# A change to a kernel

A Trainium2 kernel in Tile for eight cores. Each change is traced through the code before it is run; then its result is given, and at the end why.

## The inputs

From the reference program:

~~~python
D_MODEL = 1024
BATCH = 1
SEQ = 1024
DEPTH = 1
CTX_LEN = 256
GRID_W = 64
D_MIX = D_MODEL
D_ATTN = D_MIX // 2
D_CONV = D_MIX - D_ATTN
HEAD_DIM = 64
N_Q_HEADS = D_ATTN // HEAD_DIM
N_KV_HEADS = 2
GROUP = N_Q_HEADS // N_KV_HEADS
ROPE_AXIS_DIM = HEAD_DIM // 2
ROPE_THETA = 10000.0
Q_BLOCK = 128
CONV_WIDTH = 31
CONV_PAD = (CONV_WIDTH - 1) // 2
EPS = 1e-6
Q_LO, Q_HI = 0, D_ATTN
K_LO, K_HI = Q_HI, Q_HI + N_KV_HEADS * HEAD_DIM
V_LO, V_HI = K_HI, K_HI + N_KV_HEADS * HEAD_DIM
ZA_LO, ZA_HI = V_HI, V_HI + D_ATTN
GLU_LO, GLU_HI = ZA_HI, ZA_HI + 2 * D_CONV
ZC_LO, ZC_HI = GLU_HI, GLU_HI + D_CONV
D_IN = ZC_HI
kernel_name = "hybrid_gqa_conformer_prefix_dit_layer"
_drawn_inputs = setup_float32
def setup_float32(seed: int = 0) -> dict:
    key = jax.random.key(0)
    ks = jax.random.split(key, 20)
    nrm = jax.random.normal
    f32 = jnp.float32
    return {
        "x": nrm(ks[0], (BATCH, SEQ, D_MODEL), f32),
        "c": nrm(ks[1], (BATCH, D_MODEL), f32),
        "ctx": nrm(ks[2], (BATCH, CTX_LEN, D_MODEL), f32),
        "c_ctx": nrm(ks[3], (D_MODEL,), f32),
        "w_mod": nrm(ks[4], (DEPTH, D_MODEL, 3 * D_MODEL), f32) * D_MODEL ** -0.5,
        "b_mod": nrm(ks[5], (DEPTH, 3 * D_MODEL), f32) * 0.02,
        "norm_w": 1.0 + 0.05 * nrm(ks[6], (DEPTH, D_MODEL), f32),
        "w_in": nrm(ks[7], (DEPTH, D_MODEL, D_IN), f32) * D_MODEL ** -0.5,
        "q_norm_w": 1.0 + 0.05 * nrm(ks[8], (DEPTH, HEAD_DIM), f32),
        "k_norm_w": 1.0 + 0.05 * nrm(ks[9], (DEPTH, HEAD_DIM), f32),
        "conv_w": nrm(ks[10], (DEPTH, CONV_WIDTH, D_CONV), f32) * CONV_WIDTH ** -0.5,
        "conv_b": nrm(ks[11], (DEPTH, D_CONV), f32) * 0.02,
        "conv_ln_w": 1.0 + 0.05 * nrm(ks[12], (DEPTH, D_CONV), f32),
        "conv_ln_b": nrm(ks[13], (DEPTH, D_CONV), f32) * 0.02,
        "w_pw": nrm(ks[14], (DEPTH, D_CONV, D_CONV), f32) * D_CONV ** -0.5,
        "b_pw": nrm(ks[15], (DEPTH, D_CONV), f32) * 0.02,
        "w_out": nrm(ks[16], (DEPTH, D_MIX, D_MODEL), f32) * D_MIX ** -0.5,
    }
def setup_float32(seed=0):
    import zlib
    import numpy as np
    out = dict(_drawn_inputs(seed))
    spreads = {}
    factors = {'ctx': 6.54,
     'b_mod': 3.93,
     'norm_w': 3.327,
     'q_norm_w': 8.0,
     'k_norm_w': 8.0,
     'conv_b': 8.0,
     'conv_ln_w': 4.802,
     'conv_ln_b': 8.0,
     'b_pw': 8.0}
    for name, (base, spread) in spreads.items():
        noise = np.random.default_rng([zlib.crc32(name.encode()), seed]).standard_normal(out[name].shape)
        drawn = base * np.exp(spread * noise) if base else spread * noise
        out[name] = __import__('jax').numpy.asarray(drawn.astype(out[name].dtype))
    for name, factor in factors.items():
        out[name] = (out[name] * factor).astype(out[name].dtype)
    return out
def setup_inputs():
    return {k: jnp.asarray(v).astype(jnp.bfloat16) for k, v in setup_float32(0).items()}
~~~

## The kernel

This version passes the check below.

~~~python
import numpy as np
from concourse import bass, mybir
from concourse.libnrt import PhysicalAddress, get_dma_mask_from_physical, logical_to_physical_core_id
F32 = mybir.dt.float32
BF = mybir.dt.bfloat16
H = mybir.dt.float16
ACT = mybir.ActivationFunctionType
ALU = mybir.AluOpType
AX = mybir.AxisListType
GROUPS = [list(range(8))]
CORES = ("core_a", "core_b", "hbm")
def input_shard_spec():
    return {
        "w_mod": (None, None, CORES),
        "b_mod": (None, CORES),
        "ctx": (None, CORES, None),
        "conv_w": (None, None, CORES),
        "conv_b": (None, CORES),
    }
def rope_tables():
    tok = np.arange(1024)
    freqs = (np.float32(10000.0) ** (-np.arange(0, 32, 2, dtype=np.float32) / np.float32(32))).astype(np.float32)
    ang_r = (tok // 64).astype(np.float32)[:, None] * freqs[None]
    ang_c = (tok % 64).astype(np.float32)[:, None] * freqs[None]
    cr, sr, cc, sc = np.cos(ang_r), np.sin(ang_r), np.cos(ang_c), np.sin(ang_c)
    a = np.concatenate([cr, cr, cc, cc], axis=1)
    b = np.concatenate([sr, -sr, sc, -sc], axis=1)
    return np.ascontiguousarray(np.concatenate([a, b], axis=1).astype(np.float32))
def kernel(tc, ins, outs):
    ET = mybir.EngineType
    with tc.manual_schedule(engines={ET.PE, ET.Activation, ET.DVE, ET.Pool, ET.SP}):
        kernel(tc, ins, outs)
def kernel(tc, ins, outs):
    nc = tc.nc
    out = outs[0][0]
    x = ins["x"][0]
    ctx = ins["ctx"][0]
    w_in = ins["w_in"][0]
    V, P, S, TE = nc.vector, nc.gpsimd, nc.scalar, nc.tensor
    rope_d = nc.inline_tensor(rope_tables(), name="rope_tab")
    def after(inst, dep, why):
        tc.add_manual_dep(inst.ins, dep.ins.name, mybir.DependencyInfo(mybir.DependencyClass.Sync, mybir.DependencyReason.DATA), reason=why)
    with tc.sbuf_pool(name="sb", bufs=1) as sb, tc.psum_pool(name="ps", bufs=1) as ps, \
            tc.sbuf_pool(name="work", bufs=1) as wk:
        T = lambda shape, dt, name: sb.tile(shape, dt, name=name)
        def bank(tag, bufs, name, dt=F32):
            return ps.tile([128, 512 if dt is F32 else 1024], dt, name=name, tag=tag, bufs=bufs)
        G = lambda name, dt=F32: bank("g", 2, name, dt)
        O = lambda name, dt=F32: bank("o", 2, name, dt)
        SB = lambda name, dt=F32: bank("s", 4, name, dt)
        modg = T([16, 384], F32, "modg")
        kTm = T([65, 2, 8, 128], H, "kTm")
        kTc = T([65, 2, 2, 8, 16], H, "kTc")
        kS = T([128, 2, 1024], H, "kS")
        kSc = T([128, 2, 2, 8, 16], H, "kSc")
        vaug = T([128, 10, 2, 65], BF, "vaug")
        every = T([128, 8, 1024], BF, "every")
        ubuf = T([128, 1056], H, "ubuf")
        yrecv = T([128, 8, 64], H, "yrecv")
        V.memset(vaug[:, :, :, 64:65], 1.0)
        for k in range(2):
            V.memset(ubuf[64 * k:64 * k + 64, 0:15 - k], 0.0)
            V.memset(ubuf[64 * k:64 * k + 64, 1039 - k:1056], 0.0)
        with tc.collective(replica_groups=GROUPS, sems=8,
                           shared_outs=[modg[:], kTm[:], kTc[:], kS[64:128], kSc[64:128], vaug[:], every[:], ubuf[:], yrecv[:]]) as cc:
            s_mod, s_kv, s_u, s_y, *s_o = cc.sems
            c2 = T([128, 2, 8], BF, "c2")
            nc.sync.dma_start(out=c2[:, 0, :], in_=ins["c"][0].rearrange("(p k) -> p k", k=8))
            S.dma_start(out=c2[:, 1, :], in_=ins["c_ctx"][:].rearrange("(p k) -> p k", k=8))
            pid = nc.sync.partition_id()
            xa = T([128, 1024], BF, "xa")
            xb = T([32, 1024], BF, "xb")
            S.dma_start(out=xb[:], in_=ctx)
            nc.sync.dma_start(out=xa[:], in_=x[bass.ds(pid * 128, 128), :])
            wmod = T([128, 8, 384], BF, "wmod")
            wm = ins["w_mod"][0].rearrange("(p k) c -> p k c", k=8)
            nc.sync.dma_start(out=wmod[:, 0:4], in_=wm[:, 0:4])
            nc.sync.dma_start(out=wmod[:, 4:8], in_=wm[:, 4:8])
            bmod = T([1, 384], BF, "bmod")
            S.dma_start(out=bmod[:], in_=ins["b_mod"][:, :])
            def load_w(name, lo, hi, split=None):
                t = T([128, 8, hi - lo], BF, name)
                r = []
                for a, b in ([(lo, hi)] if split is None else [(lo, lo + split), (lo + split, hi)]):
                    r.append(nc.sync.dma_start(out=t[:, :, a - lo:b - lo], in_=w_in[:, a:b].rearrange("(k p) c -> p k c", p=128)))
                return t, r
            w_kv, _ = load_w("w_kv", 512, 768)
            rope = T([128, 128], F32, "rope")
            nc.sync.dma_start(out=rope[:], in_=rope_d[bass.ds(pid * 128, 128), :])
            warm = T([128, 512], BF, "warm")
            V.memset(warm[:], 0.0)
            cwr = T([16, 128], BF, "cwr")
            V.memset(cwr[:], 0.0)
            cwf = ins["conv_w"][0].flatten()
            P.dma_start(out=cwr[0:15, :], in_=cwf[0:1920].rearrange("(t f) -> t f", f=128))
            P.dma_start(out=cwr[15:16, 0:64], in_=cwf[1920:1984].unsqueeze(0))
            smr = T([20, 128], BF, "smr")
            P.dma_start(out=smr[0:8, :], in_=ins["norm_w"][0].rearrange("(j p) -> j p", p=128))
            ident = T([128, 128], BF, "ident")
            P.memset(ident[:], 1.0)
            P.affine_select(out=ident[:], in_=ident[:], compare_op=ALU.is_equal, fill=0.0, base=0, pattern=[[-1, 128]], channel_multiplier=1)
            qkw = T([128, 2, 64], BF, "qkw")
            P.dma_start(out=smr[8:12, :], in_=ins["b_pw"][0].rearrange("(j p) -> j p", p=128))
            P.dma_start(out=smr[12:16, :], in_=ins["conv_ln_w"][0].rearrange("(j p) -> j p", p=128))
            P.dma_start(out=smr[16:20, :], in_=ins["conv_ln_b"][0].rearrange("(j p) -> j p", p=128))
            P.dma_start(out=qkw[:, 0, :], in_=ins["q_norm_w"][:, :].to_broadcast([128, 64]))
            P.dma_start(out=qkw[:, 1, :], in_=ins["k_norm_w"][:, :].to_broadcast([128, 64]))
            cbr = T([1, 64], BF, "cbr")
            P.dma_start(out=cbr[:], in_=ins["conv_b"][:, :])
            def spin(n, w=512):
                warm_ps = G("warm_ps")
                for _ in range(n):
                    TE.matmul(warm_ps[:, 0:w], lhsT=warm[:, 0:128], rhs=warm[:, 0:w], start=True, stop=True)
            spin(10)
            tick = T([128, 2], F32, "tick")
            V.memset(tick[:], 0.0)
            S.activation(tick[0:1, 0:1], tick[0:1, 0:1], ACT.Tanh)
            nhalf = T([128, 16], F32, "nhalf")
            V.memset(nhalf[:], -0.5)
            ones_r = T([1, 128], BF, "ones_r")
            V.memset(ones_r[:], 1.0)
            ssq = T([128, 2], F32, "ssq")
            V.memset(ssq[:], 1.0)
            ksum = T([128, 4], F32, "ksum")
            V.memset(ksum[:], 64.0)
            ktm = T([65, 2, 128], H, "ktm")
            ktc = T([65, 2, 2, 16], H, "ktc")
            V.memset(ktm[64:65], 1.0)
            V.memset(ktc[64:65], 1.0)
            identh = T([128, 128], H, "identh")
            V.tensor_copy(identh[:], ident[:])
            idf = T([16, 16], F32, "idf")
            V.tensor_copy(idf[:], ident[0:16, 0:16])
            ct = T([128, 16], F32, "ct")
            sc = T([128, 2, 8], H, "sc")
            c2f = c2[:].rearrange("p v k -> p (v k)")
            S.activation(ct[:], c2f, ACT.Tanh, scale=0.5)
            V.tensor_scalar(ct[:], ct[:], 0.5, 0.5, ALU.mult, ALU.add)
            V.tensor_tensor(sc[:].rearrange("p v k -> p (v k)"), ct[:], c2f, ALU.mult)
            mod_ps = G("mod_ps")
            for k in range(8):
                TE.matmul(mod_ps[0:2, 0:384], lhsT=sc[:, :, k], rhs=wmod[:, k, :], start=(k == 0), stop=False)
            TE.matmul(mod_ps[0:2, 0:384], lhsT=ones_r[:, 0:2], rhs=bmod[:], start=False, stop=True)
            modr = T([2, 384], F32, "modr")
            spin(3)
            xsa = T([128, 1024], BF, "xsa")
            xsb = T([32, 1024], BF, "xsb")
            S.activation(xsa[:], xa[:], ACT.Square, scale=1.0 / 32, accum_out=ssq[:, 0:1])
            S.activation(xsb[:], xb[:], ACT.Square, scale=1.0 / 32, accum_out=ssq[0:32, 1:2])
            mod_done = V.tensor_copy(modr[:], mod_ps[0:2, 0:384])
            inc = cc.remote_dma_broadcast_einops(modg[:], modr[:], remote_sem=s_mod, repeat="R p f -> S (R p) f")
            cc.wait_inc(s_mod, inc, acquire=[modg[:]])
            sent = P.memset(tick[:, 1:2], 0.0)
            V.tensor_scalar(ssq[:], ssq[:], 1e-6, None, ALU.add)
            rst = T([128, 2], F32, "rst")
            P.tensor_tensor(rst[:], ssq[:], nhalf[:, 0:2], ALU.pow)
            dra = T([128, 128], H, "dra")
            drb = T([32, 32], H, "drb")
            V.tensor_scalar(dra[:], ident[:], rst[:, 0:1], None, ALU.mult)
            V.tensor_scalar(drb[:], ident[0:32, 0:32], rst[0:32, 1:2], None, ALU.mult)
            spin(2)
            xts = [SB("xt_ps"), SB("xt_ps"), SB("xc_ps")]
            for j in range(8):
                TE.matmul(xts[j // 4][:, (j % 4) * 128:(j % 4) * 128 + 128], lhsT=xa[:, j * 128:(j + 1) * 128], rhs=dra[:], start=True, stop=True)
            for j in range(8):
                TE.matmul(xts[2][:, j * 32:(j + 1) * 32], lhsT=xb[:, j * 128:(j + 1) * 128], rhs=drb[:], start=True, stop=True)
            cw_ps = G("cw_ps", BF)
            TE.transpose(cw_ps[:, 0:16], cwr[:], ident[0:16, 0:16])
            TE.transpose(cw_ps[:, 128:148], smr[:], ident[0:20, 0:20])
            smv = T([128, 20], F32, "smv")
            cw = T([128, 16], F32, "cw")
            V.tensor_scalar(cw[:], cw_ps[:, 0:16], 0.5, None, ALU.mult)
            V.tensor_copy(smv[:, 0:12], cw_ps[:, 128:140])
            V.tensor_scalar(smv[:, 12:20], cw_ps[:, 140:148], 0.5, None, ALU.mult)
            spin(2)
            w_q, r = load_w("w_q", 0, 512, 256)
            after(r[1], sent, "load order")
            w_a, r = load_w("w_a", 1280, 1792)
            w_g, r = load_w("w_g", 1792, 2304)
            tabs = T([128, 4, 64], H, "tabs")
            for i in range(2):
                P.tensor_tensor(tabs[:, 2 * i:2 * i + 2, :], rope[:, 0:128].rearrange("p (a d) -> p a d", a=2), qkw[:, i, :].unsqueeze(1).to_broadcast([128, 2, 64]), ALU.mult)
            P.tensor_scalar(tabs[:, 0:2, :], tabs[:, 0:2, :], 0.125, None, ALU.mult)
            idn = T([128, 64], H, "idn")
            P.tensor_tensor(idn[:], ident[:, 0:64], ident[:, 64:128], ALU.add)
            dg = T([128, 16, 64], H, "dg")
            P.tensor_tensor(dg[:], idn[:].unsqueeze(1).to_broadcast([128, 16, 64]), cw[:].unsqueeze(2).to_broadcast([128, 16, 64]), ALU.mult)
            md_ps = G("md_ps")
            for b in range(3):
                TE.transpose(md_ps[:, b * 16:(b + 1) * 16], modg[:, b * 128:(b + 1) * 128], idf[:])
            spin(4)
            mcol = T([128, 2, 8, 3], F32, "mcol")
            V.tensor_copy(mcol[:], md_ps[:, 0:48].rearrange("p (b r v) -> p v r b", b=3, r=8))
            mc = mcol[:].rearrange("p v r b -> p v (r b)")
            g = T([128, 2, 8], F32, "g")
            V.scalar_tensor_tensor(g[:], mc[:, :, 8:16], 1.0, smv[:, 0:8].unsqueeze(1).to_broadcast([128, 2, 8]), ALU.add, ALU.mult)
            uT = T([128, 8, 160], H, "uT")
            xm = lambda j: xts[j // 4][:, (j % 4) * 128:(j % 4) * 128 + 128]
            for j in range(8):
                if j < 4:
                    V.tensor_scalar(uT[:, j, 0:128], xm(j), g[:, 0, j:j + 1], mc[:, 0, j:j + 1], ALU.mult, ALU.add)
                else:
                    S.activation(uT[:, j, 0:128], xm(j), ACT.Identity, scale=g[:, 0, j:j + 1], bias=mc[:, 0, j:j + 1])
            uc = T([128, 8, 32], F32, "uc")
            V.tensor_tensor(uc[:], xts[2][:, 0:256].rearrange("p (j t) -> p j t", j=8), g[:, 1, :].unsqueeze(2).to_broadcast([128, 8, 32]), ALU.mult)
            V.tensor_tensor(uT[:, :, 128:160], uc[:], mc[:, 1, 0:8].unsqueeze(2).to_broadcast([128, 8, 32]), ALU.add)
            modh = T([16, 384], H, "modh")
            S.copy(modh[:], modg[:])
            gate = T([128, 1024], F32, "gate")
            def gate_rows():
                for half, parts in enumerate((((5, 128, 256, 0), (6, 0, 256, 256)), ((6, 256, 128, 0), (7, 0, 384, 128)))):
                    gt_ps = O("gt_ps")
                    for r, lo, n, at in parts:
                        TE.matmul(gt_ps[:, at:at + n], lhsT=identh[0:16, 2 * r:2 * r + 1].to_broadcast([16, 128]), rhs=modh[:, lo:lo + n], start=True, stop=True)
                    S.copy(gate[:, half * 512:half * 512 + 512], gt_ps[:])
            kv_ps = O("kv_ps")
            kc_ps = O("kc_ps")
            vc_ps = SB("vc_ps")
            for n, j in enumerate((0, 4, 1, 5, 2, 6, 3, 7)):
                TE.matmul(kv_ps[:, 0:256], lhsT=uT[:, j, 0:128], rhs=w_kv[:, j, :], start=(n == 0), stop=(n == 7))
            for j in range(8):
                TE.matmul(kc_ps[0:32, 0:128], lhsT=uT[:, j, 128:160], rhs=w_kv[:, j, 0:128], start=(j == 0), stop=(j == 7))
                TE.matmul(vc_ps[32:64, 0:128], lhsT=uT[:, j, 128:160], rhs=w_kv[:, j, 128:256], start=(j == 0), stop=(j == 7))
            q_ps = SB("q_ps")
            for j in range(8):
                TE.matmul(q_ps[:], lhsT=uT[:, j, 0:128], rhs=w_q[:, j, :], start=(j == 0), stop=(j == 7))
            hv = lambda t: t.rearrange("p h (a s e) -> p (h a) s e", a=2, s=2)
            def rope_sum(src, heads, which, name, mid=None):
                ab = wk.tile([128, 2, heads, 64], F32, name=name + "_ab")
                for a in range(2):
                    V.tensor_tensor(ab[:, a], src, tabs[:, 2 * which + a, :].unsqueeze(1).to_broadcast([128, heads, 64]), ALU.mult)
                if mid:
                    mid()
                s = wk.tile([128, heads, 64], F32, name=name + "_s")
                for half in range(2):
                    V.tensor_tensor(hv(s[:])[:, :, half, :], hv(ab[:, 0])[:, :, half, :], hv(ab[:, 1])[:, :, 1 - half, :], ALU.add)
                return s
            bc = lambda ap, n: ap.unsqueeze(2).to_broadcast([ap.shape[0], n, 64])
            kms = kv_ps[:, 0:128].rearrange("p (h d) -> p h d", d=64)
            kcs = kc_ps[0:32, 0:128].rearrange("p (h d) -> p h d", d=64)
            sqk = T([128, 2, 64], F32, "sqk")
            sqc = T([32, 2, 64], F32, "sqc")
            for h in range(2):
                S.activation(sqk[:, h], kms[:, h], ACT.Square, scale=0.125, accum_out=ksum[:, h:h + 1])
            for h in range(2):
                S.activation(sqc[:, h], kcs[:, h], ACT.Square, scale=0.125, accum_out=ksum[0:32, 2 + h:3 + h])
            V.tensor_scalar(ksum[:], ksum[:], 1e-6, None, ALU.add)
            kr = T([128, 4], F32, "kr")
            P.tensor_tensor(kr[:], ksum[:], nhalf[:, 0:4], ALU.pow)
            vm = T([128, 2, 64], BF, "vm")
            S.copy(vm[:], kv_ps[:, 128:256].rearrange("p (i d) -> p i d", i=2))
            vc = T([32, 2, 64], BF, "vc")
            S.copy(vc[:], vc_ps[32:64, 0:128].rearrange("p (i d) -> p i d", i=2))
            ks = rope_sum(kms, 2, 1, "k")
            kct = T([32, 2, 64], F32, "kct")
            V.tensor_tensor(kct[:], kcs, qkw[0:32, 1, :].unsqueeze(1).to_broadcast([32, 2, 64]), ALU.mult)
            kn = T([128, 2, 64], H, "kn")
            V.tensor_tensor(kn[:], ks[:], bc(kr[:, 0:2], 2), ALU.mult)
            kcn = T([32, 2, 64], H, "kcn")
            V.tensor_tensor(kcn[:], kct[:], bc(kr[0:32, 2:4], 2), ALU.mult)
            qv = q_ps[:].rearrange("p (h d) -> p h d", d=64)
            sqq = T([128, 64], F32, "sqq")
            qs_ = T([128, 8], F32, "qsum")
            qh = T([128, 8, 64], H, "qh")
            for kv in range(2):
                for h in range(4 * kv, 4 * kv + 4):
                    S.activation(sqq[:], qv[:, h], ACT.Square, scale=0.125, accum_out=qs_[:, h:h + 1])
                S.copy(qh[:, 4 * kv:4 * kv + 4], qv[:, 4 * kv:4 * kv + 4])
            kt_ps = SB("kt_ps", H)
            for i in range(2):
                TE.transpose(kt_ps[0:64, i * 128:(i + 1) * 128], kn[:, i, :], identh[:])
                TE.transpose(kt_ps[0:64, 256 + i * 32:256 + (i + 1) * 32], kcn[:, i, :], identh[0:32, 0:32])
            k_done = V.tensor_copy(ktm[0:64], kt_ps[0:64, 0:256].rearrange("p (i t) -> p i t", i=2))
            V.tensor_copy(ktc[0:64], kt_ps[0:64, 256:320].rearrange("p (i t e) -> p i t e", i=2, t=2))
            inc = cc.remote_dma_broadcast_einops(vaug[:, 0:8, :, 0:64], vm[:], remote_sem=s_kv, repeat="R p i d -> S p R i d")
            for t in range(2):
                inc += cc.remote_dma_broadcast_einops(vaug[:, 8 + t, :, 0:64], vc[16 * t:16 * t + 16], remote_sem=s_kv, repeat="R p i d -> S (R p) i d")
            inc += cc.remote_dma_broadcast_einops(kTm[:], ktm[:], remote_sem=s_kv, repeat="R d a b -> S d a R b")
            inc += cc.remote_dma_broadcast_einops(kTc[:], ktc[:], remote_sem=s_kv, repeat="R d a t b -> S d a t R b")
            inc += cc.remote_dma_broadcast_einops(kS[64:128].rearrange("p i (r b) -> p i r b", r=8), ktm[0:64], remote_sem=s_kv, repeat="R d a b -> S d a R b")
            inc += cc.remote_dma_broadcast_einops(kSc[64:128], ktc[0:64], remote_sem=s_kv, repeat="R d a t b -> S d a t R b")
            cc.wait_inc(s_kv, inc, acquire=[kTm[:], kTc[:], kS[64:128], kSc[64:128], vaug[:]])
            ksent = P.memset(tick[:, 1:2], 0.0)
            w_zc, r = load_w("w_zc", 2304, 2816)
            after(r[0], ksent, "load order")
            w_za, r = load_w("w_za", 768, 1280)
            V.tensor_scalar(qs_[:, 0:4], qs_[:, 0:4], 1e-6, None, ALU.add)
            V.tensor_scalar(qs_[:, 4:8], qs_[:, 4:8], 1e-6, None, ALU.add)
            qr = T([128, 8], F32, "qr")
            P.tensor_tensor(qr[:, 0:4], qs_[:, 0:4], nhalf[:, 0:4], ALU.pow)
            P.tensor_tensor(qr[:, 4:8], qs_[:, 4:8], nhalf[:, 0:4], ALU.pow)
            a_ps, g_ps = G("a_ps"), G("g_ps")
            for j in range(8):
                TE.matmul(a_ps[:], lhsT=uT[:, j, 0:128], rhs=w_a[:, j, :], start=(j == 0), stop=(j == 7))
            qn = T([128, 8, 64], H, "qn")
            qS = T([128, 4, 128], H, "qS")
            qT = T([65, 4, 2, 128], H, "qT")
            def q_half(kv):
                hs = slice(4 * kv, 4 * kv + 4)
                ab = wk.tile([128, 2, 4, 64], H, name="q_ab", bufs=2)
                V.tensor_tensor(ab[:], qh[:, hs].unsqueeze(1).to_broadcast([128, 2, 4, 64]), tabs[:, 0:2].unsqueeze(2).to_broadcast([128, 2, 4, 64]), ALU.mult)
                sm = wk.tile([128, 4, 64], H, name="q_s", bufs=2)
                for half in range(2):
                    V.tensor_tensor(hv(sm[:])[:, :, half, :], hv(ab[:, 0])[:, :, half, :], hv(ab[:, 1])[:, :, 1 - half, :], ALU.add)
                V.tensor_tensor(qn[:, hs], sm[:], bc(qr[:, hs], 4), ALU.mult)
            qts = []
            def q_tr(kv):
                qt_ps = SB("qt_ps", H)
                for p in range(2):
                    h = 4 * kv + 2 * p
                    TE.transpose(qt_ps[:, p * 128:(p + 1) * 128], qn[:, h:h + 2, :].rearrange("p h d -> p (h d)"), identh[:])
                qts.append(qt_ps[:, 0:256].rearrange("p (h t) -> p h t", h=2))
            def q_evac(kv):
                ps_ = slice(2 * kv, 2 * kv + 2)
                S.copy(qT[0:64, ps_, 0, :], qts[kv][0:64])
                S.copy(qT[0:64, ps_, 1, :], qts[kv][64:128])
            q_half(0)
            q_half(1)
            for j in range(8):
                TE.matmul(g_ps[:], lhsT=uT[:, j, 0:128], rhs=w_g[:, j, :], start=(j == 0), stop=(j == 7))
                if j == 4:
                    q_tr(0)
            q_tr(1)
            V.tensor_copy(qS[:, 0:2], qts[0])
            V.tensor_copy(qS[:, 2:4], qts[1])
            th = wk.tile([128, 512], BF, name="th")
            S.activation(th[:], g_ps[:], ACT.Tanh, scale=0.5)
            q_evac(0)
            ug = T([128, 512], H, "ug")
            us = T([64, 8, 128], H, "us")
            def glu_out():
                V.scalar_tensor_tensor(ug[:], th[:], 1.0, a_ps[:], ALU.add, ALU.mult)
            w_pw = T([128, 4, 512], BF, "w_pw")
            w_o = T([128, 8, 1024], BF, "w_o")
            wov = ins["w_out"][0].rearrange("(k p) c -> p k c", p=128)
            def glu_send():
                ut_ps = G("ut_ps", H)
                for r in range(8):
                    TE.transpose(ut_ps[0:64, r * 128:(r + 1) * 128], ug[:, r * 64:(r + 1) * 64], identh[:])
                S.copy(us[:].rearrange("p r t -> p (r t)"), ut_ps[0:64, :])
                inc = 0
                for k in range(2):
                    dst = ubuf[64 * k:64 * k + 64, 15 - k:1039 - k].rearrange("p (r t) -> p r t", r=8)
                    inc += cc.remote_dma_broadcast_einops(dst, us[:], remote_sem=s_u, rearrange="R P S F -> S P R F")
                cc.wait_inc(s_u, inc, acquire=[ubuf[:]])
                usent = P.memset(tick[:, 1:2], 0.0)
                d = nc.sync.dma_start(out=w_pw[:], in_=ins["w_pw"][0].rearrange("(k p) c -> p k c", p=128))
                after(d, usent, "load order")
                nc.sync.dma_start(out=w_o[:, 0:4], in_=wov[:, 0:4])
            zc_l = []
            def zc_mm(b):
                if b == 0:
                    zc_l.append(G("zc_ps"))
                for j in range(8):
                    TE.matmul(zc_l[0][:, b * 128:(b + 1) * 128], lhsT=w_zc[:, j, b * 128:(b + 1) * 128], rhs=uT[:, j, 0:128], start=(j == 0), stop=(j == 7))
            cv_l = []
            def conv(lo, hi):
                if lo == 0:
                    cv_l.append(G("cv_ps"))
                    TE.matmul(cv_l[0][:], lhsT=ones_r[:], rhs=cbr[:].unsqueeze(1).to_broadcast([1, 8, 64]), start=True, stop=False, skip_group_check=True)
                cv_ps = cv_l[0]
                for b in range(lo, hi):
                    for i in range(16):
                        TE.matmul(cv_ps[:, b * 64:(b + 1) * 64], lhsT=ubuf[:, 2 * i + b * 128:2 * i + b * 128 + 128], rhs=dg[:, i, :],
                                  start=False, stop=(i == 15), skip_group_check=True)
            ysend = T([128, 8, 64], H, "ysend")
            def conv_out():
                S.copy(ysend[:].rearrange("p b c -> p (b c)"), cv_l[0][:])
                inc = cc.remote_dma_broadcast_einops(yrecv[:], ysend[:], remote_sem=s_y, rearrange="R P S F -> S P R F")
                cc.wait_inc(s_y, inc, acquire=[yrecv[:]])
                ysent = P.memset(tick[:, 1:2], 0.0)
                d = nc.sync.dma_start(out=w_o[:, 4:8], in_=wov[:, 4:8])
                after(d, ysent, "load order")
            def silu_gate(z_ps, zg, name):
                t = wk.tile([128, 512], BF, name=name + "_t")
                S.activation(t[:], z_ps[:], ACT.Tanh, scale=0.5)
                h = wk.tile([128, 512], BF, name=name + "_h")
                S.activation(h[:], z_ps[:], ACT.Copy, scale=0.5)
                P.tensor_tensor(t[:], t[:], h[:], ALU.mult)
                P.tensor_tensor(zg, t[:], h[:], ALU.add)
            kTmf = kTm[:].rearrange("d i r t -> d i (r t)")
            kTcf = kTc[:].rearrange("d i t r e -> d i (t r e)")
            kScf = kSc[:].rearrange("d i t r e -> d i (t r e)")
            mx = T([128, 8, 3], F32, "mx")
            nm = T([128, 8], H, "nm")
            def s1(kv, p, c):
                h = 4 * kv + 2 * p
                n = 512 if c < 2 else 256
                lo = (kTmf[0:64, kv, c * 512:(c + 1) * 512] if c < 2 else kTcf[0:64, kv, :])
                hi = (kS[64:128, kv, c * 512:(c + 1) * 512] if c < 2 else kScf[64:128, kv, :])
                for k, rhs in ((0, lo), (1, hi)):
                    b = SB("s1")
                    TE.matmul(b[:, 0:n], lhsT=qS[64 * k:64 * k + 64, 2 * kv + p, :], rhs=rhs, start=True, stop=True)
                    V.tensor_reduce(mx[:, h + k, c:c + 1], b[:, 0:n], AX.X, ALU.max)
            def nmax(kv):
                hs = slice(4 * kv, 4 * kv + 4)
                V.tensor_reduce(nm[:, hs], mx[:, hs, :], AX.X, ALU.max, negate=True)
            def negmax(kv):
                hs = slice(4 * kv, 4 * kv + 4)
                nm_ps = SB("nm_ps")
                for h in range(4):
                    TE.matmul(nm_ps[64:65, h * 128:(h + 1) * 128], lhsT=nm[:, 4 * kv + h:4 * kv + h + 1], rhs=identh[:], start=True, stop=True)
                S.copy(qT[64:65, 2 * kv:2 * kv + 2].rearrange("p a b t -> p (a b t)"), nm_ps[64:65, :])
            oes = [None, None]
            pts = {}
            def s2(kv, i):
                s = SB("s2")
                lhsT = kTmf[:, kv, i * 128:(i + 1) * 128] if i < 8 else kTcf[:, kv, (i - 8) * 128:(i - 7) * 128]
                TE.matmul(s[:], lhsT=lhsT, rhs=qT[:, 2 * kv:2 * kv + 2], start=True, stop=True)
                pT = wk.tile([128, 2, 2, 128], BF, name="pT", bufs=12)
                S.activation(pT[:].rearrange("p a b t -> p (a b t)"), s[:], ACT.Exp)
                pts[kv, i] = pT
            def pv(kv, i):
                if i == 0:
                    oes[kv] = O("oe")
                oe, pT = oes[kv], pts.pop((kv, i))
                for h in range(4):
                    TE.matmul(oe[:, h * 65:(h + 1) * 65], lhsT=pT[:, h // 2, h % 2, :], rhs=vaug[:, i, kv, :],
                              start=(i == 0 and h == 0), stop=(i == 9), skip_group_check=True)
            mixT = T([128, 8, 128], BF, "mixT")
            rz = T([128, 8], F32, "rz")
            on = T([128, 8, 64], BF, "on")
            def onorm(kv):
                hs = slice(4 * kv, 4 * kv + 4)
                oe = oes[kv][:, 0:260].rearrange("p (h d) -> p h d", d=65)
                V.reciprocal(rz[:, hs], oe[:, :, 64])
                t = wk.tile([128, 4, 64], F32, name="onm", bufs=2)
                V.tensor_tensor(t[:], oe[:, :, 0:64], bc(rz[:, hs], 4), ALU.mult)
                V.tensor_tensor(on[:, hs], t[:], zag[:, hs], ALU.mult)
            def otr(kv):
                ot_ps = SB("ot_ps", BF)
                for b in range(2):
                    h = 4 * kv + 2 * b
                    TE.transpose(ot_ps[:, b * 128:(b + 1) * 128], on[:, h:h + 2, :].rearrange("p h d -> p (h d)"), ident[:])
                (S.copy if kv == 0 else V.tensor_copy)(mixT[:, 2 * kv:2 * kv + 2, :].rearrange("p b t -> p (b t)"), ot_ps[:, 0:256])
            zag = T([128, 8, 64], BF, "zag")
            zcg = T([128, 4, 128], BF, "zcg")
            za_l = []
            def za_mm():
                za_l.append(G("za_ps"))
                for j in range(8):
                    TE.matmul(za_l[0][:], lhsT=uT[:, j, 0:128], rhs=w_za[:, j, :], start=(j == 0), stop=(j == 7))
            s1(0, 0, 0)
            glu_out()
            s1(0, 0, 1)
            glu_send()
            q_evac(1)
            s1(0, 0, 2)
            gate_rows()
            s1(0, 1, 0)
            zc_mm(0)
            zc_mm(1)
            s1(0, 1, 1)
            zc_mm(2)
            zc_mm(3)
            silu_gate(zc_l[0], zcg[:].rearrange("p b t -> p (b t)"), "zcg")
            s1(0, 1, 2)
            za_mm()
            silu_gate(za_l[0], zag[:].rearrange("p h d -> p (h d)"), "zag")
            nmax(0)
            order = [(1, p, c) for p in range(2) for c in range(3)]
            s1(*order[0])
            negmax(0)
            conv(0, 1)
            s2(0, 0)
            for n in range(1, 6):
                s1(*order[n])
                conv(n, n + 1)
                s2(0, n)
            nmax(1)
            conv(6, 7)
            pv(0, 0)
            s2(0, 6)
            conv(7, 8)
            conv_out()
            negmax(1)
            todo = [(kv, i) for kv in range(2) for i in range(10)]
            yf = yrecv[:].rearrange("p r c -> p (r c)")
            st = T([128, 6], F32, "st")
            mv = T([128, 2], F32, "mv")
            lr = T([128, 1], F32, "lr")
            yn = T([128, 512], BF, "yn")
            yv = T([128, 4, 128], BF, "yv")
            yth = T([128, 4, 128], BF, "yth")
            ys = T([128, 4, 128], BF, "ys")
            def ln_in():
                V.bn_stats(st[:], yf)
                V.bn_aggr(mv[:], st[:])
                V.tensor_scalar(mv[:, 1:2], mv[:, 1:2], 1e-6, None, ALU.add)
                P.tensor_tensor(lr[:], mv[:, 1:2], nhalf[:, 0:1], ALU.pow)
            def ln_out():
                V.tensor_scalar(yn[:], yf, mv[:, 0:1], lr[:], ALU.subtract, ALU.mult)
            def yt():
                yt_ps = G("yt_ps", BF)
                for b in range(4):
                    TE.transpose(yt_ps[:, b * 128:(b + 1) * 128], yn[:, b * 128:(b + 1) * 128], ident[:])
                for b in range(4):
                    V.tensor_scalar(yv[:, b, :], yt_ps[:, b * 128:(b + 1) * 128], smv[:, 12 + b:13 + b], smv[:, 16 + b:17 + b], ALU.mult, ALU.add)
            done = 1
            for n in range(7, 20):
                s2(*todo[n])
                upto = min(n - 1, done + 2)
                while done < upto:
                    pv(*todo[done])
                    done += 1
                    if done == 10:
                        onorm(0)
                        ln_in()
                        ln_out()
                if n == 18:
                    yt()
            S.activation(yth[:], yv[:], ACT.Tanh)
            V.scalar_tensor_tensor(ys[:], yth[:], 1.0, yv[:], ALU.add, ALU.mult)
            for n in range(done, 20):
                pv(*todo[n])
            otr(0)
            onorm(1)
            res = T([128, 1024], BF, "res")
            fps = [SB("f_ps") for _ in range(3)]
            def proj(n, ks, first=False, last=False):
                for k in ks:
                    TE.matmul(fps[n][:, 0:256], lhsT=mixT[:, k, :], rhs=w_o[:, k, n * 256:(n + 1) * 256], start=(first and k == ks[0]), stop=(last and k == ks[-1]), skip_group_check=True)
            pw_ps = G("pw_ps")
            for m in range(4):
                for k in range(4):
                    TE.matmul(pw_ps[:, m * 128:(m + 1) * 128], lhsT=w_pw[:, k, m * 128:(m + 1) * 128], rhs=ys[:, k, :], start=(k == 0), stop=(k == 3))
            for n in range(3):
                proj(n, (0, 1), first=True)
            otr(1)
            fps.append(SB("f_ps"))
            for m in range(4):
                V.scalar_tensor_tensor(mixT[:, 4 + m, :], pw_ps[:, m * 128:(m + 1) * 128], smv[:, 8 + m:9 + m], zcg[:, m, :], ALU.add, ALU.mult)
            proj(3, (0, 1), first=True)
            for n in range(4):
                proj(n, (2, 3))
            for n in range(4):
                proj(n, (4, 5, 6, 7), last=True)
            for n in range(4):
                cs = slice(n * 256, (n + 1) * 256)
                fo = wk.tile([128, 256], BF, name="fo", bufs=2)
                V.tensor_tensor(fo[:], fps[n][:, 0:256], gate[:, cs], ALU.mult)
                V.tensor_tensor(res[:, cs], fo[:], xa[:, cs], ALU.add)
            to_root(tc, nc, cc, s_o, res, every, out)
def to_root(tc, nc, cc, sems, res, every, out):
    rows = out.rearrange("(r p) f -> p r f", p=128)
    quarters = [slice(n * 256, (n + 1) * 256) for n in range(4)]
    def phys(logical, node):
        return logical_to_physical_core_id(logical, node, trn_type="TRN2")
    for arm in tc.SwitchCoreId([mybir.EngineType.Pool, mybir.EngineType.SP], n=256):
        node = arm.node_id_4
        rank = arm.logical % 8
        root = arm.logical - rank
        dst = phys(root, node)
        if rank:
            pa = PhysicalAddress.from_phys(dst, node_id=node)
            mask = get_dma_mask_from_physical(arm.pa.phys, dst)
            for sem, cs in zip(sems, quarters):
                cc.remote_dma(every[:, rank, cs], res[:, cs], remote_sem=sem, pid=pa.pnc, routing_id=pa.rid, dma_engine_mask=mask)
        else:
            inc = sum(bin(get_dma_mask_from_physical(phys(root + r, node), dst)).count("1") for r in range(1, 8))
            for sem, cs in zip(sems, quarters):
                cc.wait_inc(sem, inc, acquire=[every[:, :, cs]])
                nc.sync.dma_start(out=rows[:, 0, cs], in_=res[:, cs])
                nc.sync.dma_start(out=rows[:, 1:8, cs], in_=every[:, 1:8, cs])
~~~

## The check

Each version is built for the chip and then run in the instruction-level simulator with its race detector on. The run must end, and the outputs must be finite and agree with the reference within bounds. A version can fail by a data race, a semaphore race, a deadlock, NaN or inf, wrong values, a read of memory that it has not written, or a refusal by the build. The simulator fills memory that was never written with NaN and refuses most reads of bytes that still belong to an earlier tile. Tile gives a tile its slot at its first write; tiles of one tag take their slots in the order in which the code first writes them, while other ready work may be reordered; a deadlock over slots is found when the kernel is built.

## Change 1, to the kernel above

~~~diff
--- before.py
+++ after.py
@@ -107,8 +107,8 @@
             P.dma_start(out=qkw[:, 1, :], in_=ins["k_norm_w"][:, :].to_broadcast([128, 64]))
             cbr = T([1, 64], BF, "cbr")
             P.dma_start(out=cbr[:], in_=ins["conv_b"][:, :])
-            def spin(n, w=512):
-                warm_ps = G("warm_ps")
+            def spin(n, warm_ps=None, w=512):
+                warm_ps = warm_ps or G("warm_ps")
                 for _ in range(n):
                     TE.matmul(warm_ps[:, 0:w], lhsT=warm[:, 0:128], rhs=warm[:, 0:w], start=True, stop=True)
             spin(10)
@@ -305,27 +305,27 @@
                 V.tensor_tensor(qn[:, hs], sm[:], bc(qr[:, hs], 4), ALU.mult)
             qts = []
             def q_tr(kv):
-                qt_ps = SB("qt_ps", H)
+                if kv == 0:
+                    qts.append(O("qt_ps", H))
                 for p in range(2):
                     h = 4 * kv + 2 * p
-                    TE.transpose(qt_ps[:, p * 128:(p + 1) * 128], qn[:, h:h + 2, :].rearrange("p h d -> p (h d)"), identh[:])
-                qts.append(qt_ps[:, 0:256].rearrange("p (h t) -> p h t", h=2))
+                    TE.transpose(qts[0][:, (2 * kv + p) * 128:(2 * kv + p + 1) * 128], qn[:, h:h + 2, :].rearrange("p h d -> p (h d)"), identh[:])
+            qt = lambda kv: qts[0][:, kv * 256:(kv + 1) * 256].rearrange("p (h t) -> p h t", h=2)
             def q_evac(kv):
                 ps_ = slice(2 * kv, 2 * kv + 2)
-                S.copy(qT[0:64, ps_, 0, :], qts[kv][0:64])
-                S.copy(qT[0:64, ps_, 1, :], qts[kv][64:128])
+                S.copy(qT[0:64, ps_, 0, :], qt(kv)[0:64])
+                S.copy(qT[0:64, ps_, 1, :], qt(kv)[64:128])
             q_half(0)
             q_half(1)
             for j in range(8):
                 TE.matmul(g_ps[:], lhsT=uT[:, j, 0:128], rhs=w_g[:, j, :], start=(j == 0), stop=(j == 7))
                 if j == 4:
                     q_tr(0)
+            V.tensor_copy(qS[:, 0:2], qt(0))
             q_tr(1)
-            V.tensor_copy(qS[:, 0:2], qts[0])
-            V.tensor_copy(qS[:, 2:4], qts[1])
+            V.tensor_copy(qS[:, 2:4], qt(1))
             th = wk.tile([128, 512], BF, name="th")
             S.activation(th[:], g_ps[:], ACT.Tanh, scale=0.5)
-            q_evac(0)
             ug = T([128, 512], H, "ug")
             us = T([64, 8, 128], H, "us")
             def glu_out():
@@ -440,37 +440,44 @@
                 za_l.append(G("za_ps"))
                 for j in range(8):
                     TE.matmul(za_l[0][:], lhsT=uT[:, j, 0:128], rhs=w_za[:, j, :], start=(j == 0), stop=(j == 7))
-            s1(0, 0, 0)
+            pairs = [(kv, p, c) for kv in range(2) for p in range(2) for c in range(3)]
+            pr = lambda n: s1(*pairs[n])
+            wa = O("warm_ps")
+            pr(0)
             glu_out()
-            s1(0, 0, 1)
+            pr(1)
+            spin(3, wa)
+            pr(2)
+            spin(2, wa)
             glu_send()
+            q_evac(0)
             q_evac(1)
-            s1(0, 0, 2)
-            gate_rows()
-            s1(0, 1, 0)
+            spin(2, wa)
+            pr(3)
             zc_mm(0)
+            pr(4)
             zc_mm(1)
-            s1(0, 1, 1)
             zc_mm(2)
+            pr(5)
             zc_mm(3)
             silu_gate(zc_l[0], zcg[:].rearrange("p b t -> p (b t)"), "zcg")
-            s1(0, 1, 2)
+            nmax(0)
+            gate_rows()
+            pr(6)
             za_mm()
             silu_gate(za_l[0], zag[:].rearrange("p h d -> p (h d)"), "zag")
-            nmax(0)
-            order = [(1, p, c) for p in range(2) for c in range(3)]
-            s1(*order[0])
+            pr(7)
             negmax(0)
-            conv(0, 1)
+            conv(0, 2)
             s2(0, 0)
-            for n in range(1, 6):
-                s1(*order[n])
-                conv(n, n + 1)
+            pr(8)
+            conv(2, 4)
+            s2(0, 1)
+            for n in range(2, 5):
+                pr(7 + n)
+                conv(2 + n, 3 + n)
                 s2(0, n)
             nmax(1)
-            conv(6, 7)
-            pv(0, 0)
-            s2(0, 6)
             conv(7, 8)
             conv_out()
             negmax(1)
@@ -496,18 +503,18 @@
                     TE.transpose(yt_ps[:, b * 128:(b + 1) * 128], yn[:, b * 128:(b + 1) * 128], ident[:])
                 for b in range(4):
                     V.tensor_scalar(yv[:, b, :], yt_ps[:, b * 128:(b + 1) * 128], smv[:, 12 + b:13 + b], smv[:, 16 + b:17 + b], ALU.mult, ALU.add)
-            done = 1
-            for n in range(7, 20):
+            done = 0
+            for n in range(5, 20):
                 s2(*todo[n])
                 upto = min(n - 1, done + 2)
                 while done < upto:
                     pv(*todo[done])
                     done += 1
                     if done == 10:
-                        onorm(0)
                         ln_in()
                         ln_out()
-                if n == 18:
+                        onorm(0)
+                if n == 16:
                     yt()
             S.activation(yth[:], yv[:], ACT.Tanh)
             V.scalar_tensor_tensor(ys[:], yth[:], 1.0, yv[:], ALU.add, ALU.mult)
@@ -520,16 +527,18 @@
             def proj(n, ks, first=False, last=False):
                 for k in ks:
                     TE.matmul(fps[n][:, 0:256], lhsT=mixT[:, k, :], rhs=w_o[:, k, n * 256:(n + 1) * 256], start=(first and k == ks[0]), stop=(last and k == ks[-1]), skip_group_check=True)
-            pw_ps = G("pw_ps")
+            pws = []
             for m in range(4):
+                if m % 2 == 0:
+                    pws.append(G("pw_ps"))
                 for k in range(4):
-                    TE.matmul(pw_ps[:, m * 128:(m + 1) * 128], lhsT=w_pw[:, k, m * 128:(m + 1) * 128], rhs=ys[:, k, :], start=(k == 0), stop=(k == 3))
+                    TE.matmul(pws[-1][:, (m % 2) * 128:(m % 2) * 128 + 128], lhsT=w_pw[:, k, m * 128:(m + 1) * 128], rhs=ys[:, k, :], start=(k == 0), stop=(k == 3))
             for n in range(3):
                 proj(n, (0, 1), first=True)
             otr(1)
             fps.append(SB("f_ps"))
             for m in range(4):
-                V.scalar_tensor_tensor(mixT[:, 4 + m, :], pw_ps[:, m * 128:(m + 1) * 128], smv[:, 8 + m:9 + m], zcg[:, m, :], ALU.add, ALU.mult)
+                V.scalar_tensor_tensor(mixT[:, 4 + m, :], pws[m // 2][:, (m % 2) * 128:(m % 2) * 128 + 128], smv[:, 8 + m:9 + m], zcg[:, m, :], ALU.add, ALU.mult)
             proj(3, (0, 1), first=True)
             for n in range(4):
                 proj(n, (2, 3))
~~~

### Trace

**Step 1. The diff, hunk by hunk.**
- `spin` gains `warm_ps=None` ahead of `w`. Without a tile it takes one of tag `g`, as before.
- `q_tr`: two `qt_ps` tiles of tag `s` become one float16 tile of tag `o`, columns 0:512. `qt(kv)` slices it. The `qS` copies move apart, and `q_evac(0)` moves down.
- Score section: `pairs`/`pr` replace the explicit calls and `order`. `wa` (tag `o`) takes spins. `gate_rows`, `nmax(0)`, `conv` and `s2` move, and the early `pv(0, 0)` and `s2(0, 6)` go.
- Drain loop: `done = 0`, `range(5, 20)`, `onorm(0)` after the layer norm, `yt()` at 16.
- `pw_ps` becomes two tiles of tag `g`.

**Step 2. `spin`.** Printed calls are `spin(10)`, `spin(3)`, `spin(2)`, `spin(4)`: none passes `w` positionally, so the new second parameter catches nothing. In `warm_ps or G("warm_ps")` the operand is a tile object or None. A plain object is true. How the tile class answers truth is not printed, and nothing shown makes it false or raising. If false it would take a `g` tile, which is considered again in step 4.

**Step 3. Columns of `qt_ps`.** `O("qt_ps", H)` gives [128, 1024] float16, 2 KiB, one bank. `q_tr(0)` writes columns 0:128 and 128:256, and `q_tr(1)` writes 256:384 and 384:512. `qt(0)` reads 0:256 and `qt(1)` reads 256:512, each written in full. Could the second transposes harm the first half? The Trainium skill's PSUM page says a transpose of 2-byte elements never accumulates and clears only the bank's bits, not its data; with unit step and even runs starting on a 4-byte boundary each element lands at its own address. Runs of 128 that start at columns 0, 128, 256 and 384 satisfy that, so the first half stays.

**Step 4. Slots of tag `o`, two of them.** First writes in order: `kv_ps`, `kc_ps`, `qt_ps`, `wa`, `gt_ps`, `gt_ps`, `oe`, `oe`.
- `qt_ps` follows `kv_ps`, whose readers are the squares, `vm` and `rope_sum`, all in the code before `q_tr(0)`.
- `wa` follows `kc_ps`, whose readers `sqc` and `kct` are earlier too.
- The first `gt_ps` needs `qt_ps` or `wa` free: the last readers of `qt_ps` are `q_evac(1)` and `V.tensor_copy(qS[:, 2:4], qt(1))`, both before `gate_rows()`.
- The second needs the other of the two free as well: the last `spin(2, wa)` stands before `pr(3)`.
- `oe` 0 and 1 need the two `S.copy(gate...)` instructions, well before.
No release lies behind its successor in the code. In the false-tile case of step 2, extra `g` tiles would also be transient and unread: `a_ps` and `g_ps` have their readers `th` and `glu_out` before the first spin.

**Step 5. Bank conflict in `qt_ps`.** The order in the code is transposes 0, DVE copy of `qt(0)`, transposes 1, DVE copy of `qt(1)`, then ACT copies of both halves after `glu_send()`. DVE and ACT reads and PE writes meet in one bank, and the Trainium skill counts even read against read from two engines as a collision. All go through one tile, and Tile serializes any same-bank pair of two engines within a tensor. PE's `q_tr(1)` thus waits for the first DVE copy, which needs only `q_tr(0)`; `q_half(1)` was issued to DVE ahead of that copy. No ring forms there.

**Step 6. Moved reads of `qT` and `qS`.** `s1` reads `qS`: `pr(0)` to `pr(5)` have kv 0 and 1 half each: the list runs kv, p, c, so 0–5 are kv 0 and 6–11 are kv 1. Both `qS` copies precede `pr(0)`. `qT[0:64]` is written by both `q_evac` calls before `s2(0, 0)`. Row 64 for kv 0 comes from `negmax(0)`, after `nmax(0)`, which follows `pr(5)`: all `mx[:, 0:4, 0:3]` are present.

**Step 7. Trips of the score section.** `pr` calls: 0,1,2,3,4,5,6,7,8, then `7 + n` for n = 2,3,4 gives 9,10,11. Twelve in all; `nmax(1)` follows 11. Conv: (0,2), (2,4), then (4,5), (5,6), (6,7), and (7,8): eight blocks, each once, and the bias matmul with `start=True` occurs only at lo 0. `zc_mm` runs 0 to 3 with its first call allocating. `s2` done so far: 0 to 4.

**Step 8. Tag `g`.** Late order: `a_ps`, `g_ps`, `ut_ps`, `zc_ps`, `za_ps`, `cv_ps`, `yt_ps`, `pw_ps`, `pw_ps`. `ut_ps` needs `glu_out`; `zc_ps` needs `th` and the earlier readers; `za_ps` needs `us`; `cv_ps` needs the two ACT reads of `zc_ps`; `yt_ps` needs the za reads; the first `pw_ps` needs `conv_out`, the second the `yv` reads. Those `yv` reads precede `ys`, which the projection consumes anyway. No wait points backwards.

**Step 9. Tag `s`, four slots.** Each `s1` tile is freed by a DVE reduce, each `s2` by an ACT exp, `nm_ps` by an ACT copy. Could PE at `pr(8)` wait on a tile whose reader waits on PE further on? The preceding users are `pr(6)`/`pr(7)` reduces, `nm_ps` copy and `s2(0, 0)` exp; each needs only PE work already issued. `ot_ps` and `f_ps` keep their order, with three `f_ps` plus one `ot_ps` filling four until the evacuation of `otr(1)`.

**Step 10. Drain loop.** n = 5: `s2`, upto = min(4, 2) = 2, `pv` 0,1. n = 6: upto 4. n = 7: upto 6. n = 8: min(7, 8) = 7; thereafter done = n − 1. At n = 11 done reaches 10, so `ln_in`, `ln_out`, `onorm(0)` run once. n = 19 leaves done = 18, and the tail does 18 and 19. Live `pT` tiles peak at 6 of 12. `todo[10]` first reads row 64 of kv 1, written by `negmax(1)` earlier.

**Step 11. Layer norm before `onorm(0)`.** DVE now waits for `yrecv` first. Does any core's conv send need `onorm(0)`? `conv_out()` stands before the loop and depends on `cv_l[0]` only. `otr(0)` reads `on` after the loop. `yt()` at 16 follows `ln_out` at 11. The cross-core wait closes.

**Step 12. `pws`.** m = 0,1 use tile 0 columns 0:128, 128:256; m = 2,3 tile 1 likewise. The reader uses `pws[m // 2]` and `(m % 2) * 128`, matching. Groups within a bank are sequential, each with start and stop.

**Step 13. Remote waits.** No `wait_inc` or increment changed; `glu_send`, `conv_out` and their `after` edges are intact, merely placed among other calls.

**Step 14. Weighing.** No fault was met. The riskiest new access is the shared `qt_ps` bank, written by PE between DVE and ACT reads; the single tile `qts.append(O("qt_ps", H))` puts all of them under one dependency record, and disjoint column slices keep the data. The residual doubt is slot order under reordering and the truth of a tile. The forecast is a pass.

Verdict before the run: it passes the check (chance of passing: 86 in 100).

### Result

The version passed the check.

## Why change 1 passed

A near version deadlocked:

~~~text
concourse.bass_interp.DeadlockException: Deadlock detected!
Tile warm_ps_467 (needed by I-468, InstMatmult from kernel.py::113) is waiting for a slot of tag 'o' of pool 'ps' (bufs=2); all of that tag's slots are held by qt_ps_429, qt_ps_435.
If the tiles on a line above must be live at the same time, raise bufs= for their tag or give some of them another tag.
Core 0, ins I-469, InstMatmult from kernel.py::113 deadlocked waiting for instruction I-468, InstMatmult from kernel.py::113 to start in instruction I-469
Core 0, ins I-470, InstMatmult from kernel.py::113 deadlocked waiting for instruction I-469, InstMatmult from kernel.py::113 to start in instruction I-470
[cut]
~~~

From that version to this one:

~~~diff
--- before.py
+++ after.py
@@ -108,6 +108,6 @@
             cbr = T([1, 64], BF, "cbr")
             P.dma_start(out=cbr[:], in_=ins["conv_b"][:, :])
-            def spin(n, w=512, where=G):
-                warm_ps = where("warm_ps")
+            def spin(n, warm_ps=None, w=512):
+                warm_ps = warm_ps or G("warm_ps")
                 for _ in range(n):
                     TE.matmul(warm_ps[:, 0:w], lhsT=warm[:, 0:128], rhs=warm[:, 0:w], start=True, stop=True)
@@ -306,13 +306,14 @@
             qts = []
             def q_tr(kv):
-                qt_ps = O("qt_ps", H)
+                if kv == 0:
+                    qts.append(O("qt_ps", H))
                 for p in range(2):
                     h = 4 * kv + 2 * p
-                    TE.transpose(qt_ps[:, p * 128:(p + 1) * 128], qn[:, h:h + 2, :].rearrange("p h d -> p (h d)"), identh[:])
-                qts.append(qt_ps[:, 0:256].rearrange("p (h t) -> p h t", h=2))
+                    TE.transpose(qts[0][:, (2 * kv + p) * 128:(2 * kv + p + 1) * 128], qn[:, h:h + 2, :].rearrange("p h d -> p (h d)"), identh[:])
+            qt = lambda kv: qts[0][:, kv * 256:(kv + 1) * 256].rearrange("p (h t) -> p h t", h=2)
             def q_evac(kv):
                 ps_ = slice(2 * kv, 2 * kv + 2)
-                S.copy(qT[0:64, ps_, 0, :], qts[kv][0:64])
-                S.copy(qT[0:64, ps_, 1, :], qts[kv][64:128])
+                S.copy(qT[0:64, ps_, 0, :], qt(kv)[0:64])
+                S.copy(qT[0:64, ps_, 1, :], qt(kv)[64:128])
             q_half(0)
             q_half(1)
@@ -321,7 +322,7 @@
                 if j == 4:
                     q_tr(0)
+            V.tensor_copy(qS[:, 0:2], qt(0))
             q_tr(1)
-            V.tensor_copy(qS[:, 0:2], qts[0])
-            V.tensor_copy(qS[:, 2:4], qts[1])
+            V.tensor_copy(qS[:, 2:4], qt(1))
             th = wk.tile([128, 512], BF, name="th")
             S.activation(th[:], g_ps[:], ACT.Tanh, scale=0.5)
@@ -442,14 +443,15 @@
             pairs = [(kv, p, c) for kv in range(2) for p in range(2) for c in range(3)]
             pr = lambda n: s1(*pairs[n])
+            wa = O("warm_ps")
             pr(0)
             glu_out()
             pr(1)
-            spin(3, where=O)
+            spin(3, wa)
             pr(2)
-            spin(2, where=O)
+            spin(2, wa)
             glu_send()
             q_evac(0)
             q_evac(1)
-            spin(2, where=O)
+            spin(2, wa)
             pr(3)
             zc_mm(0)
~~~

Tag `o` has two slots, and the change adds two users to it: `qt_ps` and the warm-up tile. The place most easily broken is the spins, which are issued while `qt_ps` still waits for its ACT reads in `q_evac`.

In the near version `q_tr` did `qt_ps = O("qt_ps", H)` on each call, so two `qt_ps` tiles filled both slots. `spin(3, where=O)` then asked for a third before `q_evac(0)` and `q_evac(1)`. The message says so: `warm_ps_467` waits for a slot of tag `o`, "held by qt_ps_429, qt_ps_435". The likely ring: PE stops at that matmul, `glu_send`'s transposes stand behind it on PE, and ACT's `S.copy(us...)`, ahead of the `q_evac` copies, waits for those transposes.

Here `if kv == 0: qts.append(O("qt_ps", H))` puts both halves in one bank, 512 float16 columns, and `wa = O("warm_ps")` is taken once and passed to all three spins. `wa` gets the other slot, left by `kv_ps` or `kc_ps`, whose readers need nothing from the spins. The first `gt_ps` comes after both `q_evac` calls. The deciding rule, two slots and no reuse before the last reader, comes from the code and the message.

On a chip. No chip run of this version is shown, and a pass in the simulator leaves that open.

The trace in hindsight. The forecast was right. Step 4 decided it: it lists `qt_ps` on `kv_ps`'s slot, `wa` on `kc_ps`'s and `gt_ps` after both `q_evac` calls, and the pass agrees.

Step 6 is false in "`pr(0)` to `pr(5)` have kv 0 and 1 half each": `pairs` runs kv outermost, so all six are kv 0, as the rest of that sentence says. The conclusion stands on the corrected count.

The result settles the slot-order doubt of step 14.

To carry over. When PSUM tiles move to a tag with few slots, list that tag's tiles in first-write order and check that each slot's last reader does not sit, on its own in-order queue, behind work that needs the tile waiting for the slot.
